# A change to a kernel

A Trainium2 kernel in Tile. Each change is traced through the code before it is run; then its result is given, and at the end why.

## The inputs

From the reference program:

~~~python
D_MODEL = 1024
BATCH = 1
SEQ = 256
DEPTH = 1
CHUNK = 64
Q_BLOCK = 128
EPS = 1e-6
MLA_HEADS = 8
MLA_NOPE = 64
MLA_ROPE = 32
MLA_QK = MLA_NOPE + MLA_ROPE
MLA_V = 64
MLA_Q_LORA = 384
MLA_KV_LORA = 256
ROPE_THETA = 10000.0
DIFF_HEADS = 4
DIFF_HEAD_DIM = 64
DIFF_V = 2 * DIFF_HEAD_DIM
REL_BUCKETS = 32
REL_MAX_DIST = 128
MIX_WIDTH = MLA_HEADS * MLA_V + DIFF_HEADS * DIFF_V
IN_WIDTHS = (MLA_Q_LORA, MLA_KV_LORA, MLA_ROPE,
             DIFF_HEADS * 2 * DIFF_HEAD_DIM, DIFF_HEADS * 2 * DIFF_HEAD_DIM, DIFF_HEADS * DIFF_V)
IN_WIDTH = sum(IN_WIDTHS)
IN_SPLITS = np.cumsum(IN_WIDTHS)[:-1].tolist()
N_GROUPS = 4
EXPERTS_PER_GROUP = 4
N_EXPERTS = N_GROUPS * EXPERTS_PER_GROUP
TOP_K = 2
D_EXPERT = 512
DEPTH_2 = 2
N_META = 16
CHUNK_2 = 128
PAD = CHUNK_2 - N_META
CONV_A_WIDTH = D_MODEL
CONV_A_K = 3
SSD_HEAD_DIM = 64
SSD_HEADS = D_MODEL // SSD_HEAD_DIM
SSD_INNER = SSD_HEADS * SSD_HEAD_DIM
SSD_GROUPS = 4
SSD_STATE = 128
SSD_CONV_K = 4
RET_HEADS = 4
def setup_inputs(seed=0):
    out = dict(first_inputs(seed))
    for name, value in second_inputs(seed + 1).items():
        if name != "x":
            out[name + "_2"] = value
    return out
def setup_inputs(seed=0):
    import zlib
    import numpy as np
    out = dict(_drawn_inputs(seed))
    spreads = {}
    factors = {'mla_cq_g': 8.0,
     'mla_ckv_g': 3.457,
     'mla_q_g': 7.144,
     'mla_k_g': 6.988,
     'diff_q_g': 4.896,
     'diff_k_g': 6.652,
     'b_rg': 22.204,
     'b_re': 45.457,
     'ssd_conv_b_2': 2.92,
     'ssd_norm_2': 31.898,
     'norm_ffn_post_2': 3.184,
     'diff_subln_g': 3.257,
     'norm_mix_post_2': 2.767}
    for name, (base, spread) in spreads.items():
        noise = np.random.default_rng([zlib.crc32(name.encode()), seed]).standard_normal(out[name].shape)
        drawn = base * np.exp(spread * noise) if base else spread * noise
        out[name] = __import__('jax').numpy.asarray(drawn.astype(out[name].dtype))
    for name, factor in factors.items():
        out[name] = (out[name] * factor).astype(out[name].dtype)
    return out
~~~

## The kernel

This version passes the check below. Parts that the changes do not touch are left out, as marked.

~~~python
import math
from contextlib import ExitStack
import numpy as np
import concourse.bass as bass
import concourse.bacc as bacc
import concourse.tile as tile
from concourse import mybir
from concourse._compat import with_exitstack
from concourse.bass_utils import run_bass_kernel_spmd as _run
F32 = mybir.dt.float32
F32R = mybir.dt.float32r
BF16 = mybir.dt.bfloat16
# ... lines 13 to 15 left out
AX = mybir.AxisListType
P = 128
D = 1024
KD = D // P
SEQ = 256
META = 16
T2 = SEQ + META
EPS = 1e-6
NEG = -1e30
NEXP = 16
# ... lines 26 to 58 left out
def _consts():
# ... lines 60 to 79 left out
    s32 = np.concatenate([-np.ones(16, f32), np.ones(16, f32)])
    k_sg = np.concatenate([np.ones(64, f32), s32, s32])
# ... lines 82 to 95 left out
    stri = (p[:, None] < p[None, :]).astype(f32)
    iota = np.ascontiguousarray(np.broadcast_to(np.arange(256, dtype=f32)[None, :], (P, 256)))
    cm = [("ident", ident), ("iota", iota), ("m_st", strict), ("m_ca", causal), ("m_c", m_c)]
    c1a = [("trig", trig), ("step", _rows(step)), ("thr", thrc), ("kblk", kblk)]
    c1b = [("blk64", blk64), ("o96", o96), ("o96b", o96b), ("ysum", ysum), ("stri", stri), ("m_att", m_att), ("first4", first4)]
    pos = (112 + np.arange(T2)).astype(f32)
# ... lines 102 to 105 left out
    for h in range(4):
        lg = np.log(1.0 - 2.0 ** (-5.0 - h))
        c = np.arange(T2)
# ... lines 109 to 114 left out
def pack(i):
# ... lines 116 to 119 left out
    o["metaT"] = np.ascontiguousarray(f["meta_2"].T.reshape(KD, P, META).transpose(1, 0, 2))
# ... lines 121 to 127 left out
    for n, nm in enumerate(("lambda_q1", "lambda_k1", "lambda_q2", "lambda_k2")):
# ... lines 129 to 141 left out
    for n, part in enumerate((parta, parts)):
        o["c1" + "ab"[n]] = _pack_cols(part, C1)
        C1.update({nm: (n,) + C1[nm] for nm, _ in part})
# ... lines 145 to 148 left out
    for l in range(2):
# ... lines 150 to 160 left out
        o7 = 3 * D + D + 2048
# ... lines 162 to 168 left out
    def mix(*ws):
        return np.stack([a.reshape(D, -1, P) for a in ws], axis=2).reshape(D, -1)
# ... lines 171 to 180 left out
    gu = np.stack([f["w_gate"][0], f["w_up"][0]], axis=1).reshape(NEXP, 2, 2, 4, P, 512)
    dn = f["w_down"][0].reshape(NEXP, 1, 4, P, 2, 512).transpose(0, 1, 4, 2, 3, 5)
    gud = [gu.reshape(NEXP, 4, 4, P, 512), dn.reshape(NEXP, 2, 4, P, 512)]
    o["w_moe"] = np.ascontiguousarray(np.concatenate(gud, axis=1).transpose(0, 1, 3, 2, 4)).reshape(NEXP, 6, P, 2048)
    for l in range(2):
        w = f["w_in_2"][l]
        at = np.cumsum([0, D, D, D, D, 2 * D, 16, D, D, D, D, D, D, D, 4 * D])
        ab, ac, ax, z, xbc, _, rq, rk, rv, rg, sq, sk, sv, gt = [w[:, at[j]:at[j + 1]] for j in range(14)]
        o[f"sb{l}"] = _chunks(np.concatenate([sv, mix(sq, sk)], axis=1), 2)
        def heads(*ws):
            return np.concatenate([a.reshape(D, 4, -1) for a in ws], axis=2).reshape(D, -1)
        o[f"ret{l}"] = _chunks(np.concatenate([rv, heads(rq, rk, rg)], axis=1), 2)
        o[f"ssd{l}"] = _chunks(heads(xbc[:, :D], xbc[:, D:D + 512], xbc[:, D + 512:], z), 2)
        o[f"cv{l}"] = _chunks(mix(ac, ax, ab), 2)
        o[f"gu{l}"] = np.concatenate([
            _chunks(mix(gt[:, n * D:(n + 1) * D], f["w_branch_2"][l, n]), 2) for n in (1, 3, 0, 2)], axis=0)
# ... lines 197 to 200 left out
        for n, (a, b) in enumerate(((0, 8), (8, 16), (16, 22))):
            o[f"fo{l}_{n}"] = np.ascontiguousarray(fo[:, :, :, a:b]).reshape(4, P, 2 * (b - a) * P)
    return o
@with_exitstack
def kernel_body(ctx, tc, a, out, dbg=None):
    nc = tc.nc
    ET = mybir.EngineType
    PS = bass.MemoryType.PSUM
    const = ctx.enter_context(tc.tile_pool(name="const", bufs=1))
    wp = ctx.enter_context(tc.tile_pool(name="wp", bufs=3))
    sp = ctx.enter_context(tc.tile_pool(name="sp", bufs=3))
    hp = ctx.enter_context(tc.tile_pool(name="hp", bufs=1))
    mp = ctx.enter_context(tc.tile_pool(name="mp", bufs=1))
    act = nc.scalar.activation
    V = nc.vector
    def mm(o, l, r, start, stop):
        nc.tensor.matmul(o, l, r, start=start, stop=stop, skip_group_check=True)
    def stt(o, in0, s, in1, op0, op1):
        V.scalar_tensor_tensor(o, in0, s, in1, op0, op1)
    def show(name, ap):
        if dbg is not None and name in dbg:
            nc.sync.dma_start(dbg[name], ap)
    hm_ = {tag: hp.tile([P, KD, T2], F32, name=tag, tag=tag) for tag in ("h", "m")}
    def hold(tag):
        return hm_[tag]
    def raw_in(src, w=2048):
        raw = wp.tile([P, 2048], F32, name="raw", tag="raw")
        nc.sync.dma_start(raw[:, :w], src)
        return raw
    def split(s, n_el, pool=None):
        wh = (pool or sp).tile([P, 1024], F32R, name="wh", tag="wh")
        wl = (pool or sp).tile([P, 1024], F32R, name="wl", tag="wl")
        act(wh[:, :n_el], s, AF.Copy)
        V.tensor_sub(wl[:, :n_el], s, wh[:, :n_el].bitcast(F32))
        return wh, wl
    def wstream(src, kt, per, n, first=None):
        unit = max(1, 8 // kt)
        def units():
            for ci in range(n):
                raw = first if ci == 0 and first is not None else raw_in(src[ci], per * kt * P)
                for u in range(0, per, unit):
                    nu = min(unit, per - u)
                    n_el = nu * kt * P
                    yield nu, split(raw[:, u * kt * P:u * kt * P + n_el], n_el)
        def wk(w_, m):
            return lambda k: w_[:, (m * kt + k) * P:(m * kt + k + 1) * P]
        for nu, (wh, wl) in units():
            for m in range(nu):
                yield wk(wh, m), wk(wl, m)
    def acc_fm(ps, wh, wl, kt, xh, xl, k0=0, start=True, stop=True, cols=None):
        c = cols or slice(0, P)
        for k in range(kt):
            mm(ps, wh(k)[:, c], xh[k0 + k], start and k == 0, False)
            mm(ps, wh(k)[:, c], xl[k0 + k], False, False)
        for k in range(kt):
            mm(ps, wl(k)[:, c], xh[k0 + k], False, stop and k == kt - 1)
    def tok_rows(pss, src, per, xh, xl):
        kt = len(xh)
        for c in range(kt // per):
            raw = raw_in(src[c], per * 512)
            for u in range(per // 2):
                wh, wl = split(raw[:, u * 1024:(u + 1) * 1024], 1024)
                for i in range(2):
                    k, f = c * per + u * 2 + i, slice(i * 512, i * 512 + 512)
                    for j, ps in enumerate(pss):
                        t = slice(j * P, (j + 1) * P)
                        mm(ps, xh[k][:, t], wh[:, f], k == 0, False)
                        mm(ps, xh[k][:, t], wl[:, f], False, False)
                        mm(ps, xl[k][:, t], wh[:, f], False, k == kt - 1)
                yield
    nc.scalar.preload_act_table_set("natural_log_exp_and_others")
    ident = const.tile([P, P], F32, name="ident")
    ones = const.tile([P, P], F32, name="ones")
    nc.gpsimd.memset(ones, 1.0)
    nones = const.tile([P, P], F32, name="nones")
    nc.gpsimd.memset(nones, -1.0)
    eps = const.tile([P, 1], F32, name="eps")
    nc.gpsimd.memset(eps, EPS)
    identb = const.tile([P, P], BF16, name="identb")
    def mk_hilo(pool, tag):
        def f(src, w):
            hi = pool.tile([P, T2], F32R, name=tag, tag=tag)[:, :w]
            lo = pool.tile([P, T2], F32R, name=tag, tag=tag)[:, :w]
            act(hi, src, AF.Copy)
            V.tensor_sub(lo, src, hi.bitcast(F32))
            return hi, lo
        return f
    def mk_rstd(scr):
        def f(ps, w, n, parts=P):
            r = scr(w, parts)
            act(r, ps, AF.Ln, scale=1.0 / n, bias=eps[:parts])
            act(r, r, AF.Exp, scale=-0.5)
            return r
        return f
    def sigm(scr, ps, w, eng=None):
        e = scr(w)
        act(e, ps, AF.Exp, scale=-1.0)
        (eng or V).tensor_scalar(e, e, 1e18, 1.0, ALU.min, ALU.add)
        act(e, e, AF.Ln)
        act(e, e, AF.Exp, scale=-1.0)
        return e
    mod = mp.tile([P, 48], F32, name="mod")
    cs = mp.tile([P, 8], F32, name="cs")
    cls = []
    for l in range(2):
# ... lines 306 to 312 stand in the diff
    hm = moe.enter_context(tc.tile_pool(name="hm", bufs=1))
    def hbig(n):
        return hm.tile([P, 1024], F32R, name=f"hb{n}", tag=f"hb{n}")
    front = ExitStack()
    fp = front.enter_context(tc.tile_pool(name="fp", bufs=1))
    fs = front.enter_context(tc.tile_pool(name="fs", bufs=8))
    fw = front.enter_context(tc.tile_pool(name="fw", bufs=2))
    f2 = front.enter_context(tc.tile_pool(name="f2", bufs=4))
    ff = front.enter_context(tc.tile_pool(name="ff", bufs=6))
    fb = front.enter_context(tc.tile_pool(name="fb", bufs=4))
    fa = front.enter_context(tc.tile_pool(name="fa", bufs=2))
    pg = front.enter_context(tc.tile_pool(name="pg", bufs=2, space=PS))
    py = front.enter_context(tc.tile_pool(name="py", bufs=4, space=PS))
    pn = front.enter_context(tc.tile_pool(name="pn", bufs=1, space=PS))
    pb = front.enter_context(tc.tile_pool(name="pb", bufs=1, space=PS))
    def scr(w, parts=P):
        return fs.tile([P, 384], F32, name="s", tag="s")[:parts, :w]
    def fsc(w, parts=P):
        return ff.tile([P, SEQ], F32, name="f", tag="f")[:parts, :w]
    def keep(tag, w=SEQ, dt=F32):
        return fp.tile([P, w], dt, name=tag, tag=tag)
    def psg(w=512):
        return pg.tile([P, 512], F32, name="g", tag="g")[:, :w]
    def psy(w=512):
        return py.tile([P, 512], F32, name="y", tag="y")[:, :w]
    def psn(w=512):
        return pn.tile([P, 512], F32, name="n", tag="n")[:, :w]
    def psb(w=512):
        return pb.tile([P, 512], F32, name="b", tag="b")[:, :w]
    def khilo(tag, src, w=SEQ, big=None):
        t = keep(big or tag, 2 * w, F32R)
        hi, lo = t[:, :w], t[:, w:]
        act(hi, src, AF.Copy)
        V.tensor_sub(lo, src, hi.bitcast(F32))
        return hi, lo
    def sumsq(srcs, w, sc_, lhs=None):
        ps = psn(w)
        for n, s in enumerate(srcs):
            q = sc_(w)
            act(q, s, AF.Square)
            mm(ps, lhs if lhs is not None else ones, q, n == 0, n == len(srcs) - 1)
        return ps
    rstd_f = mk_rstd(fsc)
    rstd_s = mk_rstd(scr)
    ct, cv = mp.tile([P, 8], F32, name="ct"), mp.tile([P, 8], F32, name="cv")
# ... lines 358 to 366 left out
    def ada_load(group, ci, pool=None):
        if pool is wp:
            raw = raw_in(a["w_ada"][group * 4 + ci])
        else:
            raw = fw.tile([P, 2048], F32, name="araw", tag="araw")
            nc.sync.dma_start(raw, a["w_ada"][group * 4 + ci])
        return raw.rearrange("p (m k c) -> p m k c", m=2, k=KD)
    def ada_pe(ps, rv, ci, m, first, k0=0):
# ... lines 375 to 377 left out
    def ada_v(rv, ms=slice(0, 2), k1_=KD, fill=lambda k: None):
        accu = fa.tile([P, 2, P], F32, name="accu", tag="accu")
        V.tensor_scalar(accu[:, ms], rv[:, ms, 0], cs[:, 0:1], None, ALU.mult)
        for k in range(1, k1_):
            fill(k)
            stt(accu[:, ms], rv[:, ms, k], cs[:, k:k + 1], accu[:, ms], ALU.mult, ALU.add)
# ... lines 384 to 395 left out
    def ada_end(ps, group):
# ... lines 397 to 400 left out
        s = slice(group * 8, group * 8 + 8)
        V.tensor_tensor(mod[:, s], cp, k1("b_ada")[:, s], ALU.add)
    def ada(group, eng):
        ps = psb(P)
        held = []
        first = True
        for n, (ci, e) in enumerate(eng):
            rv = ada_load(group, ci)
            if e is None:
# ... lines 410 to 412 left out
            else:
                held.append((ci, ada_v(rv) if e is V else ada_g(rv)))
            if n < 3:
                yield
        for n, (ci, accu) in enumerate(held):
# ... lines 418 to 421 left out
    def chain(*gs):
        for g in gs:
            yield from g
    def take(g, n):
        for _ in range(n):
            next(g, None)
# ... lines 428 to 430 left out
    def k1(n):
        i, s, w = C1[n]
        return c1[i][:, s:s + w]
    late = ((0, G_), (1, None), (2, V), (3, None))
    adas = chain(*[ada(n, late) for n in range(2, 5)])
    def ada_last():
        ps = psb(P)
# ... lines 438 to 444 left out
    sh1, sc1, g1, sh2, sc2, g2 = [mcol(n) for n in range(6)]
    thr = fp.tile([P, 64], F32, name="thr")
    bias = fp.tile([P, 384, 4], F32, name="bias")
    dpart = [mp.tile([P, 16], BF16, name=f"dp{n}") for n in range(3)]
    posf = fp.tile([P, 320], F32, name="posf")
    bpss = []
    def bias_add():
        done = len(bpss) - (1 if at[1] % 32 else 0)
        for n, bps in bpss[:done]:
            o = slice(n * 128, n * 128 + 128)
            V.tensor_tensor(bias[:, o], bps, k1("m_att")[:, o].unsqueeze(2).broadcast_to([P, 128, 4]), ALU.add)
# ... lines 456 to 459 left out
    def bias_sm(n):
        for _ in range(n):
            qt, kt = tiles[at[0] // 32]
            gk = kt * 32 + at[0] % 32
            sm = fb.tile([P, P], BF16, name="sm", tag="sm", bufs=13)
# ... lines 465 to 467 left out
    def bias_mm(n):
        for _ in range(n):
# ... lines 470 to 475 left out
            for n_, d in enumerate(dpart):
# ... lines 477 to 487 left out
    reg = ExitStack()
    reg.enter_context(tc.manual_schedule(engines={ET.PE, ET.DVE, ET.Activation, ET.Pool, ET.SP}))
    nc.sync.dma_start(cv, a["cv"])
    act(ct, cv, AF.Exp, scale=-1.0)
# ... lines 492 to 502 left out
    xall = hold("h")
    nc.sync.dma_start(xall[:, :, META:], a["xT"])
    x = [xall[:, k, META:] for k in range(KD)]
    r0 = [ada_load(0, 0, wp), ada_load(0, 1), ada_load(0, 2), ada_load(0, 3, wp)]
    raw0 = raw_in(a["w_in"][0])
    nc.sync.dma_start(c1[1], a["c1b"])
    iota = const.tile([P, SEQ], F32, name="iota")
    nc.sync.dma_start(iota, a["iota"])
    for l in range(2):
        nc.sync.dma_start(cls[l], a["cl"][l])
    nc.sync.dma_start(hold("h")[:, :, :META], a["metaT"])
# ... lines 514 to 516 left out
    mm(dps, k1("step")[:32], k1("relb")[:32], True, True)
# ... lines 518 to 521 left out
    V.tensor_scalar(thr, posf[:, SEQ:], k1("thr"), None, ALU.subtract)
    tr = k1("trig")
# ... lines 524 to 528 left out
    def angles():
# ... lines 530 to 532 left out
        for c in (p1, p2, p3):
            yield stt(ang, kf, -c, ang, ALU.mult, ALU.add)
# ... lines 535 to 538 left out
    def parts():
        delta = mp.tile([P, 4], F32, name="delta")
        yield V.tensor_copy(delta, dps)
        dblk = mp.tile([P, 4, 4], F32, name="dblk")
# ... lines 543 to 635 left out
    st = chain((wp0.pop(0) for _ in range(2)), wstream(a["w_in"][1:], KD, 2, 6))
# ... lines 637 to 655 left out
        ps = psg(SEQ)
# ... lines 657 to 661 left out
    def normed(tag, ts, n, cols):
        r = rstd_f(sumsq(ts, SEQ, fsc), SEQ, n)
        hs, ls = [], []
# ... lines 665 to 672 left out
    ps = psg(SEQ)
# ... lines 674 to 694 left out
        ps = psg(SEQ)
# ... lines 696 to 704 left out
        act(r, r, AF.Ln, scale=1.0 / 96, bias=eps)
        act(r, r, AF.Exp, scale=-0.5)
# ... lines 707 to 715 left out
    for _ in tok_rows(pss, a["w_uv"], 2, ckh, ckl):
# ... lines 717 to 719 left out
    def softmax_rows(s, o, scale):
        mx = fb.tile([P, 8], F32, name="mx", tag="mx")
        cut = (slice(0, 128), slice(128, 384))
        for n, c in enumerate(cut):
            V.tensor_reduce(mx[:, n:n + 1], s[:, c], AX.X, ALU.max)
        V.tensor_scalar(mx[:, 2:4], mx[:, 0:2], -scale, None, ALU.mult)
        for n, c in enumerate(cut):
            act(o[:, c], s[:, c], AF.Exp, scale=scale, bias=mx[:, 2 + n:3 + n], accum_out=mx[:, 4 + n:5 + n])
        V.reciprocal(mx[:, 6:8], mx[:, 4:6])
        return [(c, mx[:, 6 + n:7 + n]) for n, c in enumerate(cut)]
    def pT_of(pm):
        ps = psy(384)
# ... lines 732 to 734 left out
        act(t, ps, AF.Copy)
# ... lines 736 to 739 left out
    def mla_q():
        ps = psg().rearrange("p (i t) -> p i t", i=2)
        for i in range(2):
            acc_fm(ps[:, i], *next(st2), 3, cqh, cql, start=i == 0)
        q = fs2()
        act(q, ps, AF.Square)
        sps = psn().rearrange("p (i t) -> p i t", i=2)
        for i in range(2):
            mm(sps[:, i], k1("o96b" if i else "o96"), q[:, i], i == 0, True)
        r = fs2()
        act(r, sps, AF.Ln, scale=1.0 / 96, bias=eps)
        act(r, r, AF.Exp, scale=-0.5)
        t = keep(f"qp{len(qs) // 2}", 2 * SEQ)
        tv = t.rearrange("p (i t) -> p i t", i=2)
        for i in range(2):
            stt(tv[:, i], ps[:, i], k1("qg")[:, i:i + 1], r[:, i], ALU.mult, ALU.mult)
# ... lines 756 to 767 left out
    for h in range(8):
# ... lines 769 to 773 left out
        if h % 2:
            take(dproj, 1)
        else:
            take(adas, 1)
        take(dproj if h < 2 else adas, 2 if h in (3, 5) else 1)
# ... lines 779 to 787 left out
        if h % 2:
            f = scr(SEQ)
            act(f, ops, AF.Copy)
# ... lines 791 to 793 left out
    take(dproj, 12)
    take(biases, 24)
    bias_add()
    lq = mp.tile([64, 2], F32, name="lq")
    lm = k1("lam")[:64].rearrange("p (m n) -> p m n", n=2)
    V.tensor_tensor(lq, lm[:, :, 0], lm[:, :, 1], ALU.mult)
    lps = psn(2)
    mm(lps, ones[:64], lq, True, True)
    le = mp.tile([P, 2], F32, name="le")
    act(le, lps, AF.Exp)
    nlam = mp.tile([P, 1], F32, name="nlam")
    stt(nlam, le[:, 1:2], -(0.8 - 0.6), le[:, 0:1], ALU.add, ALU.subtract)
    def diff_a(h):
        pms = []
        for m in range(2):
            r_ = slice(64 * m, 64 * m + 64)
# ... lines 810 to 813 left out
            stt(u, s, 0.125, bias[:, :, h], ALU.mult, ALU.add)
# ... lines 815 to 817 left out
    xm = hold("m")
    def o_mla():
        st = wstream(a["w_oa"], 4, 4, 2)
        for m in range(KD):
            ps = psg(SEQ)
            acc_fm(ps, *next(st), 4, cat_h, cat_l)
            stt(xm[:, m, :SEQ], ps, g1[:, m:m + 1], x[m], ALU.mult, ALU.add)
            yield
    omla = o_mla()
    alast = ada_last()
    nxt = diff_a(0)
    for h in range(4):
# ... lines 830 to 832 left out
        take(alast, (2, 1, 1, 1)[h])
        take(omla, 2)
        for n in range(2):
            c, rd = r1[n]
            V.tensor_scalar(p1_[:, c], p1_[:, c], rd, nlam, ALU.mult, ALU.mult)
            stt(p0[:, c], p0[:, c], r0[n][1], p1_[:, c], ALU.mult, ALU.add)
        t = pT_of(p0)
        o = psy(SEQ)
        vs = slice(h * P, h * P + P)
# ... lines 842 to 846 left out
        stt(f, o, k1("subln"), r, ALU.mult, ALU.mult)
        act(f, f, AF.Copy, scale=0.8)
        hi, lo = khilo(f"od{h}", f, big=f"qp{h}")
        cat_h.append(hi)
        cat_l.append(lo)
    stt(colA[:, 8:], sc2, 1.0, k1("norm2"), ALU.add, ALU.mult)
    wr = k1("wr").rearrange("p (k e) -> p k e", e=20)
# ... lines 854 to 859 left out
    cb = mp.tile([P, 20], F32, name="cb")
    V.tensor_tensor(cb, cst, k1("bias20"), ALU.add)
    st = wstream(a["w_ob"], 4, 4, 2)
    nps = psn(SEQ)
    def logits(k):
        for j in range(2):
            mm(lg[:, j], x1[k][:, j * P:(j + 1) * P], wra[:, k], False, k == KD - 1)
    def squares(q, first, last):
        mm(nps, ones, q, first, last)
        for j in range(2):
            mm(ssp[:, j:j + 1], q[:, j * P:(j + 1) * P], ones[:, 0:1], False, last)
    qs_ = scr(SEQ)
    pre, ready = [], {}
    def early(n):
        ready[0, n // 2, n % 2] = split(pre[n // 2][:, n % 2 * 1024:n % 2 * 1024 + 1024], 1024)
    def o_diff():
        two = [(psg(SEQ), next(st)) for _ in range(2)]
        for ps, (wh, wl) in two:
            acc_fm(ps, wh, wl, 3, cat_h, cat_l, k0=4, stop=False)
        for ps, (wh, wl) in two:
            acc_fm(ps, lambda k: wh(3), lambda k: wl(3), 1, cat_h, cat_l, k0=7, start=False)
            yield ps
        for m in range(2, KD):
            ps = psg(SEQ)
            acc_fm(ps, *next(st), 4, cat_h, cat_l, k0=4)
            yield ps
    for m, ps in enumerate(o_diff()):
# ... lines 887 to 889 left out
        stt(t, ps, g1[:, m:m + 1], t, ALU.mult, ALU.add)
        q = scr(SEQ) if m else qs_
        act(q, t, AF.Square)
        if 0 < m < KD - 1:
            G_.tensor_tensor(qs_, qs_, q, ALU.add)
        x1.append(t)
        show(f"x1_{m}", t)
        if m == KD - 2:
            pre.extend(raw_in(a["w_moe"][0, c]) for c in range(3))
            early(0)
            early(1)
    ht = [[hbig(2 * q + i).rearrange("p (j c) -> p j c", j=2) for i in range(2)] for q in range(2)]
    reg = ExitStack()
    reg.enter_context(tc.manual_schedule(engines={ET.PE, ET.DVE, ET.Activation, ET.Pool}))
    take(alast, 1)
# ... lines 905 to 907 left out
    rs2 = mp.tile([P, 2], F32, name="rs2")
    act(rs2, ssp, AF.Ln, scale=1.0 / D, bias=eps)
    act(rs2, rs2, AF.Exp, scale=-0.5)
    rs = rstd_s(nps, SEQ, D)
    rt = mp.tile([P, 2, 20], F32, name="rt")
    for j in range(2):
        stt(rt[:, j], lg[:, j], rs2[:, j:j + 1], cb, ALU.mult, ALU.add)
    take(alast, 1)
    def h2(k, e):
        if e == "d":
            stt(x[k], x1[k], colA[:, 8 + k:9 + k], rs, ALU.mult, ALU.mult)
            V.tensor_scalar(x[k], x[k], sh2[:, k:k + 1], None, ALU.add)
        elif e == "p":
            G_.tensor_tensor(x[k], x1[k], rs, ALU.mult)
            G_.tensor_scalar(x[k], x[k], colA[:, 8 + k:9 + k], sh2[:, k:k + 1], ALU.mult, ALU.add)
        else:
            V.tensor_tensor(x[k], x1[k], rs, ALU.mult)
            act(x[k], x[k], AF.Identity, scale=colA[:, 8 + k:9 + k], bias=sh2[:, k:k + 1])
    def ht_gen():
        for g in range(2):
            for j in range(2):
                ps = psy()
                for k in range(4):
                    nc.tensor.transpose(ps[:, k * P:(k + 1) * P], x[g * 4 + k][:, j * P:(j + 1) * P], ident)
                hi, lo = ht[0][g][:, j], ht[1][g][:, j]
                last_hi.append(act(hi, ps, AF.Copy))
                V.tensor_sub(lo, ps, hi.bitcast(F32))
                yield
    last_hi = []
    hts = ht_gen()
    w = mp.tile([P, 2, 96], F32, name="rw")
    f4 = k1("first4").unsqueeze(1)
    def b4(c):
        return c.unsqueeze(len(c.shape)).broadcast_to(list(c.shape) + [4])
    def top(src, mxc, oh, tmp, tm):
        f = f4 if len(src.shape) == 3 else f4.unsqueeze(1)
        yield V.tensor_reduce(mxc, src, AX.X, ALU.max)
        yield V.tensor_tensor(tmp, src, b4(mxc), ALU.is_equal)
        yield V.tensor_tensor(tmp, tmp, f.broadcast_to(list(src.shape)), ALU.mult)
        yield V.tensor_reduce(tm, tmp, AX.X, ALU.max)
        yield V.tensor_tensor(oh, tmp, b4(tm), ALU.is_equal)
    def grp(n):
        return w[:, :, n:n + 16].rearrange("p j (g e) -> p j g e", g=4)
    g4, e16 = rt[:, :, 0:4], rt[:, :, 4:20].rearrange("p j (g e) -> p j g e", g=4)
    gm, tm, gsum = w[:, :, 0], w[:, :, 1], w[:, :, 2]
# ... lines 953 to 998 stand in the diff
        V.tensor_tensor(oh1, oh1, b4(v1), ALU.mult)
# ... lines 1000 to 1064 stand in the diff
                for u in range(2):
                    wh, wl = early.pop((e, c0 + c, u), None) or split(raw[:, u * 1024:(u + 1) * 1024], 1024, wr_)
# ... lines 1067 to 1089 stand in the diff
                nc.tensor.transpose(ps[:, i * P:(i + 1) * P], st["sg"][:, i * P:(i + 1) * P], ident)
            st["het"] = [e1.tile([P, 4, P], F32R, name=f"het{q}", tag=f"het{q}") for q in range(2)]
            pv = ps.rearrange("p (k s) -> p k s", k=4)
# ... lines 1093 to 1182 stand in the diff
    gn = ctx.enter_context(tc.tile_pool(name="gn", bufs=16))
    ga = ctx.enter_context(tc.tile_pool(name="ga", bufs=24))
    gy = ctx.enter_context(tc.tile_pool(name="gy", bufs=32))
    NB_ = T2 - P
    bs = ctx.enter_context(tc.tile_pool(name="bs", bufs=8))
    bf = ctx.enter_context(tc.tile_pool(name="bf", bufs=6))
    vp = ctx.enter_context(tc.tile_pool(name="vp", bufs=1))
    vt = vp.tile([P, 2, 1024], F32, name="vt")
    nc.sync.dma_start(vt.rearrange("p a b -> p (a b)"), a["ssd0"][0])
    xp = ctx.enter_context(tc.tile_pool(name="xp", bufs=2))
    c2p = ctx.enter_context(tc.tile_pool(name="c2p", bufs=1))
    pg2 = ctx.enter_context(tc.tile_pool(name="pg2", bufs=3, space=PS))
    py2 = ctx.enter_context(tc.tile_pool(name="py2", bufs=4, space=PS))
    pn2 = ctx.enter_context(tc.tile_pool(name="pn2", bufs=1, space=PS))
    def gen(w=T2):
        return ga.tile([P, T2], F32, name="a", tag="a")[:, :w]
    def scr(w, parts=P):
        return bs.tile([P, T2 + NB_], F32, name="s", tag="s")[:parts, :w]
    def fsc(w, parts=P):
        return bf.tile([P, T2], F32, name="f", tag="f")[:parts, :w]
    def psg(w=512):
        return pg2.tile([P, 512], F32, name="g", tag="g")[:, :w]
    def psy(w=512):
        return py2.tile([P, 512], F32, name="y", tag="y")[:, :w]
    def psn(w=512):
        return pn2.tile([P, 512], F32, name="n", tag="n")[:, :w]
    hilo_n = mk_hilo(gn, "n")
    hilo_y = mk_hilo(gy, "y")
    hilo_a = mk_hilo(ga, "a")
    rstd_s = mk_rstd(scr)
    rstd_f = mk_rstd(fsc)
    def sumsq(srcs, w, sc_):
        ps = psn(w)
        for n, s in enumerate(srcs):
            q = sc_(w)
            act(q, s, AF.Square)
            mm(ps, ones, q, n == 0, n == len(srcs) - 1)
        return ps
    def sumsq2(srcs, w):
        qs_ = [scr(w) for _ in srcs]
        for q, s in zip(qs_, srcs):
            act(q, s, AF.Square)
        nc.gpsimd.tensor_tensor(qs_[0], qs_[0], qs_[1], ALU.add)
        ps = psn(w)
        mm(ps, ones, qs_[0], True, True)
# ... lines 1228 to 1241 left out
    KA, KB, KC = slice(0, P), slice(P, 2 * P), slice(2 * P, T2)
    NB = T2 - P
    selc = c2p.tile([48, 16], F32R, name="selc")
    def layer(l, hs, rs=None):
        first = l == 0
        q0 = 0 if first else META
        TQ = T2 - q0
        tq = slice(q0, T2)
        oB, oC, W2 = P - q0, 2 * P - q0, TQ + NB
        cl = cls[l]
        def kc(n, m=None):
            s, w = C2[n]
            return cl[:, s:s + w] if m is None else cl[:, s + m:s + m + 1]
        if rs is None:
            rs = rstd_s(sumsq(hs, T2, scr), T2, D)
        xh, xl, xt = [], [], {}
        with tc.manual_schedule(engines={ET.DVE}):
            for k in range(KD + 2):
                if k < KD:
                    xt[k] = scr(T2)
                    stt(xt[k], hs[k], kc("nmp", k), rs, ALU.mult, ALU.mult)
                    xh.append(gn.tile([P, T2], F32R, name="n", tag="n"))
                    act(xh[k], xt[k], AF.Copy)
                if k >= 2:
                    xl.append(gn.tile([P, T2], F32R, name="n", tag="n"))
                    V.tensor_sub(xl[k - 2], xt.pop(k - 2), xh[k - 2].bitcast(F32))
        xhq = [t[:, tq] for t in xh]
        xlq = [t[:, tq] for t in xl]
        def proj(st, w=T2, q=False):
            ps = psg(w)
            acc_fm(ps, *next(st), KD, xhq if q else xh, xlq if q else xl)
            return ps
        def softplus(z, w, parts=P):
            u = scr(w, parts)
            act(u, z, AF.Abs)
            act(u, u, AF.Exp, scale=-1.0)
            act(u, u, AF.Ln, bias=1.0)
            o = scr(w, parts)
            stt(o, z, 0.0, u, ALU.max, ALU.add)
            return o
        ys = {}
        gst = wstream(a[f"gu{l}"], KD, 2, 32)
        merged = []
        mg_ = hold("m")
        def gated(n):
            last = n == 2
            yh, yl = [t[0] for t in ys[n]], [t[1] for t in ys[n]]
            for m in range(KD):
                pgt = proj(gst, TQ, True)
                sg = sigm(fsc, pgt, TQ)
                yield
                pu = psg(TQ)
                acc_fm(pu, *next(gst), KD, yh, yl)
                if n == 1:
                    t = mg_[:, m, :TQ]
                    V.tensor_tensor(t, sg, pu, ALU.mult)
                    merged.append(t)
                else:
                    V.tensor_tensor(sg, sg, pu, ALU.mult)
                    V.tensor_tensor(merged[m], merged[m], sg, ALU.add)
# ... lines 1302 to 1304 left out
        wdh = mp.tile([P, KD * 16], F32R, name="wdh", tag="wdh")
        wdl = mp.tile([P, KD * 16], F32R, name="wdl", tag="wdl")
        act(wdh, kc("wdt"), AF.Copy)
        V.tensor_sub(wdl, kc("wdt"), wdh.bitcast(F32))
        ea = mp.tile([16, 1], F32, name="ea", tag="ea")
        act(ea, kc("alog")[:16], AF.Exp)
        tmS = mp.tile([P, 2, 2, 16], F32, name="tmS", tag="tmS")
        tm0 = mp.tile([16, 32], F32, name="tm0", tag="tm0")
        nac = mp.tile([P, 32], F32, name="nac", tag="nac")
        acs = mp.tile([48, T2], F32R, name="acs", tag="acs")
        M0 = mp.tile([16, 16, 16], F32, name="M0", tag="M0")
        nac0 = mp.tile([16, 16], F32, name="nac0", tag="nac0")
# ... lines 1317 to 1320 left out
        def ssd_pre():
            if first:
                act(selc, k2("selc")[:48], AF.Copy)
            nc.gpsimd.memset(acs.bitcast(F32), 0.0)
            ps = psg(T2)
            acc_fm(ps[:16], lambda k: wdh[:, k * 16:(k + 1) * 16], lambda k: wdl[:, k * 16:(k + 1) * 16], KD, xh, xl, cols=slice(0, 16))
            dtr = scr(T2, 16)
            act(dtr, ps[:16], AF.Identity, bias=kc("dtb")[:16])
            dt = softplus(dtr, T2, 16)
            aa = scr(T2, 16)
# ... lines 1331 to 1334 left out
            for s, sl in enumerate((KA, KB)):
# ... lines 1336 to 1346 left out
            mm(ps[:, 16:32], ones, ams[0], False, True)
            V.tensor_scalar(nac, ps, -1.0, None, ALU.mult)
            ps = psy(T2)
            mm(ps[:16, KA], ams[0], k2("tri"), True, False)
            mm(ps[:16, KB], ams[1], k2("tri"), False, False)
            mm(ps[:16, KB], ams[0], ones, False, False)
            mm(ps[:16, KC], a0, tri16, False, False)
            for s in range(2):
                mm(ps[:16, KC], ams[s], ones[:, :16], False, s == 1)
            act(acs[0:16], ps[:16], AF.Copy)
            V.tensor_tensor(acs[32:48], ps[:16], acs[0:16].bitcast(F32), ALU.subtract)
# ... lines 1358 to 1361 left out
            mm(ps[:16, 0:256], ones[:16, :16], rt.rearrange("p h l -> p (h l)"), True, False)
# ... lines 1363 to 1366 left out
            act(M0, M0, AF.Exp)
            yield
        st1 = wstream(a[f"ssd{l}"], KD, 2, 12, vt.rearrange("p a b -> p (a b)") if first else None)
        def conv_silu(m):
            ps = proj(st1)
            u = fsc(T2)
            act(u, ps, AF.Identity, scale=kc("cw3", m), bias=kc("cb", m))
            for s in range(1, 4):
                stt(u[:, s:], ps[:, :T2 - s], kc(f"cw{3 - s}", m), u[:, s:], ALU.mult, ALU.add)
            sg = sigm(fsc, u, T2, nc.gpsimd)
            t = gen()
            nc.gpsimd.tensor_tensor(t, sg, u, ALU.mult)
            return t
        def gate_silu(st):
            ps = proj(st, TQ, True)
            t = gen(TQ)
            sg = sigm(fsc, ps, TQ)
            V.tensor_tensor(t, sg, ps, ALU.mult)
# ... lines 1385 to 1397 left out
        def ssd_mix(g):
            hsl = slice(g * 4, g * 4 + 4)
# ... lines 1400 to 1403 left out
            for s, sl in enumerate((KA, KB)):
# ... lines 1405 to 1463 left out
        def weave(main, side):
            for _ in main:
                next(side, None)
            for _ in side:
                pass
# ... lines 1469 to 1570 left out
        for _ in sb_proj(0):
# ... lines 1572 to 1604 left out
        def ret_proj(r):
            rq = yield from rope(TQ, tq, True)
            rk = yield from rope(T2, slice(0, T2), False)
            gs = []
# ... lines 1609 to 1612 left out
        def ret_mix(r):
            rq, rk, gs = ret.pop(r)
# ... lines 1615 to 1645 left out
        for _ in v_rows(st2, evac2):
            pass
        for _ in ret_proj(0):
# ... lines 1649 to 1652 left out
        st = wstream(a[f"cv{l}"], KD, 2, 12)
# ... lines 1654 to 1703 left out
        st = wstream(a[f"wo{l}"], KD, 2, 4)
# ... lines 1705 to 1726 left out
        st = wstream(a[f"fi{l}"], KD, 2, KFF)
        ah, al = [], []
        for m in range(KFF):
# ... lines 1730 to 1733 left out
            sg = sigm(fsc, g, TQ)
# ... lines 1735 to 1752 left out
    with tc.block(schedule_with_timeline_sim=True):
        hs = layer(0, hs, rs0)
        for k in range(KD):
            show(f"l0_{k}", hs[k])
        hs = layer(1, hs)
# ... lines 1758 to 1776 left out
~~~

## The check

Each version is built for the chip and then run in the instruction-level simulator with its race detector on. The run must end, and the outputs must be finite and agree with the reference within bounds. A version can fail by a data race, a semaphore race, a deadlock, NaN or inf, wrong values, a read of memory that it has not written, or a refusal by the build. The simulator fills memory that was never written with NaN and refuses most reads of bytes that still belong to an earlier tile. Tile gives a tile its slot at its first write; tiles of one tag take their slots in the order in which the code first writes them, while other ready work may be reordered; a deadlock over slots is found when the kernel is built.

## Change 1, to the kernel above

~~~diff
--- before.py
+++ after.py
@@ -306,7 +306,7 @@
         cl = mp.tile([P, a["cl"].shape[2]], F32, name=f"cl{l}")
         cls.append(cl)
     gate = mp.tile([P, 2, 16], F32, name="gate")
-    sel = mp.tile([P, 2, 16], F32, name="sel")
+    sel = mp.tile([P, 2, 4], F32, name="sel")
     cnt = mp.tile([1, 1], I32, name="cnt")
     x1 = []
     moe = ExitStack()
@@ -953,46 +953,36 @@
     ohg, tmp, gex, te = [w[:, :, 4 + 4 * n:8 + 4 * n] for n in range(4)]
     oh1, e2, oh2, tq = [grp(20 + 16 * n) for n in range(4)]
     v1, v2 = [w[:, :, 84 + 4 * n:88 + 4 * n] for n in range(2)]
-    cg, ce = top(g4, gm, ohg, tmp, tm), top(e16, v1, oh1, tq, te)
-    for n, _ in enumerate(cg):
-        next(ce)
+    h2(6, "p")
+    h2(7, "p")
+    for n, _ in enumerate(top(g4, gm, ohg, tmp, tm)):
         if n < 4:
             h2(n, "a")
-        else:
-            h2(6, "p")
-            h2(7, "p")
-    stt(e2, oh1, -3e38, e16, ALU.mult, ALU.add)
-    ce = top(e2, v2, oh2, tq, te)
+    pp = psg(12)
+    mm(pp[:, 0:4], k1("stri"), ohg[:, 0], True, True)
+    mm(pp[:, 4:8], k1("stri"), ohg[:, 1], True, False)
+    mm(pp[:, 4:8], ones, ohg[:, 0], False, True)
+    mm(pp[:, 8:12], ones, ohg[:, 0], True, False)
+    mm(pp[:, 8:12], ones, ohg[:, 1], False, True)
     h2(4, "d")
-    take(ce, 2)
-    V.tensor_tensor(gex, g4, b4(gm), ALU.subtract)
-    act(gex, gex, AF.Exp)
+    stt(sel, pp[:, 0:8].rearrange("p (j e) -> p j e", j=2), 1.0, ohg, ALU.add, ALU.mult)
     h2(5, "d")
-    take(ce, 3)
-    both = e2
-    V.tensor_tensor(both, oh1, oh2, ALU.add)
-    V.tensor_tensor(v2, v2, v1, ALU.subtract)
-    V.tensor_reduce(gsum, gex, AX.X, ALU.add)
-    msk = mp.tile([P, 2, 16], F32, name="msk")
-    V.tensor_tensor(msk.rearrange("p j (g e) -> p j g e", g=4), b4(ohg), both, ALU.mult)
-    act(v2, v2, AF.Exp)
-    take(alast, 1)
-    take(hts, 2)
-    pp = psg(48)
-    mm(pp[:, 0:16], k1("stri"), msk[:, 0], True, True)
-    mm(pp[:, 16:32], k1("stri"), msk[:, 1], True, False)
-    mm(pp[:, 16:32], ones, msk[:, 0], False, True)
-    mm(pp[:, 32:48], ones, msk[:, 0], True, False)
-    mm(pp[:, 32:48], ones, msk[:, 1], False, True)
-    stt(sel, pp[:, 0:32].rearrange("p (j e) -> p j e", j=2), 1.0, msk, ALU.add, ALU.mult)
     V.tensor_scalar(sel, sel, -1.0, None, ALU.add)
-    V.tensor_reduce(w[0:1, 0, 0:1], pp[0:1, 32:48], AX.X, ALU.max)
-    routed = V.tensor_copy(cnt, w[0:1, 0, 0:1])
-    take(hts, 2)
+    V.tensor_reduce(w[0:1, 0, 3:4], pp[0:1, 8:12], AX.X, ALU.max)
+    routed = V.tensor_copy(cnt, w[0:1, 0, 3:4])
+    take(hts, 4)
     take(alast, 8)
     reg.close()
     front.close()
     def gates():
+        take(top(e16, v1, oh1, tq, te), 5)
+        stt(e2, oh1, -3e38, e16, ALU.mult, ALU.add)
+        take(top(e2, v2, oh2, tq, te), 5)
+        V.tensor_tensor(gex, g4, b4(gm), ALU.subtract)
+        act(gex, gex, AF.Exp)
+        V.tensor_tensor(v2, v2, v1, ALU.subtract)
+        act(v2, v2, AF.Exp)
+        V.tensor_reduce(gsum, gex, AX.X, ALU.add)
         stt(v1, v2, 1.0, gsum.unsqueeze(2).broadcast_to([P, 2, 4]), ALU.add, ALU.mult)
         V.reciprocal(v1, v1)
         V.tensor_tensor(v2, v2, v1, ALU.mult)
@@ -1000,65 +990,66 @@
         V.tensor_tensor(oh2, oh2, b4(v2), ALU.mult)
         V.tensor_tensor(oh1, oh1, oh2, ALU.add)
         V.tensor_tensor(gate.rearrange("p j (g e) -> p j g e", g=4), b4(ohg), oh1, ALU.mult)
-    def experts(s0, pre, early):
+    hs = [hold("h")[:, k] for k in range(KD)]
+    rs0 = mp.tile([P, T2], F32, name="rs0")
+    def experts(s0, base, pre, early):
         mo = ExitStack()
         q = "r" if s0 else "e"
         e1 = mo.enter_context(tc.tile_pool(name=q + "1", bufs=1 if s0 else 2))
-        e2_ = mo.enter_context(tc.tile_pool(name=q + "2", bufs=2 if s0 else 3))
-        wr_ = mo.enter_context(tc.tile_pool(name=q + "w", bufs=1 if s0 else 5))
+        e2_ = mo.enter_context(tc.tile_pool(name=q + "2", bufs=2 if s0 else 4))
+        wr_ = mo.enter_context(tc.tile_pool(name=q + "w", bufs=1 if s0 else 4))
+        xr_ = mo.enter_context(tc.tile_pool(name=q + "x", bufs=1 if s0 else 2))
         pyb = mo.enter_context(tc.tile_pool(name=q + "y", bufs=1, space=PS))
         pge = mo.enter_context(tc.tile_pool(name=q + "g", bufs=3, space=PS))
-        pne = mo.enter_context(tc.tile_pool(name=q + "n", bufs=1, space=PS))
+        pne = mo.enter_context(tc.tile_pool(name=q + "n", bufs=3, space=PS))
         def esc(w=512):
             return e2_.tile([P, 512], F32, name="es", tag="es")[:, :w]
         def peg():
             return pge.tile([P, 512], F32, name="g", tag="g")
         def pen():
             return pne.tile([P, 512], F32, name="n", tag="n")
+        nraw = [0]
         def chunk(e, c):
-            if s0:
-                raw = wr_.tile([P, 2048], F32, name="raw", tag="raw")
-                nc.sync.dma_start(raw, a["w_moe"][e, c])
-                return raw
             if pre:
                 return pre.pop(0)
-            return raw_in(a["w_moe"][e, c])
-        yb = [pyb.tile([P, 2, SEQ], F32, name=f"yb{i}") for i in range(4)]
-        def gather(p):
-            G = e1.tile([P, 2, 2 * P], F32R, name="G", tag="G")
-            for i in range(2):
-                for j in range(2):
-                    V.tensor_scalar(G[:, j, i * P:(i + 1) * P], iota[:, s0:s0 + P], sel[:, j, 2 * p + i:2 * p + i + 1], None, ALU.is_equal)
-            if not s0 and p == 0:
+            if s0 or nraw[0] % (2 + 3) >= 3:
+                raw = xr_.tile([P, 2048], F32, name="raw", tag="raw")
+                nc.sync.dma_start(raw, a["w_moe"][e, c])
+            else:
+                raw = raw_in(a["w_moe"][e, c])
+            nraw[0] += 1
+            return raw
+        grp_ = [{} for _ in range(4)]
+        def gather(g):
+            st = grp_[g]
+            G = st["G"] = e1.tile([P, 2, P], F32R, name="G", tag="G")
+            for j in range(2):
+                V.tensor_scalar(G[:, j], iota[:, s0:s0 + P], sel[:, j, g:g + 1], None, ALU.is_equal)
+            if not s0 and g == 0:
                 gates()
-            xg = [e1.tile([P, KD, 2 * P], F32R, name=f"xg{q}", tag=f"xg{q}") for q in range(2)]
-            for i in range(2):
-                st = sts[2 * p + i]
-                st["G"] = G[:, :, i * P:(i + 1) * P]
-                st["xg"] = [t[:, :, i * P:(i + 1) * P] for t in xg]
+            xg = st["xg"] = [e1.tile([P, KD, P], F32R, name=f"xg{q}", tag=f"xg{q}") for q in range(2)]
             for q in range(2):
-                for m in range(4):
-                    ps = (peg if p == 0 and m % 2 else pen)().rearrange("p (f s) -> p f s", f=2)
-                    for f in range(2):
-                        k = m * 2 + f
+                for m in range(2):
+                    ps = pen().rearrange("p (f s) -> p f s", f=4)
+                    for f in range(4):
                         for j in range(2):
-                            mm(ps[:, f], ht[q][k // 4][:, j, k % 4 * P:(k % 4 + 1) * P], G[:, j], f == 0 and j == 0, j == 1)
-                    act(xg[q][:, m * 2:m * 2 + 2], ps, AF.Copy)
+                            mm(ps[:, f], ht[q][m][:, j, f * P:(f + 1) * P], G[:, j], f == 0 and j == 0, j == 1)
+                    act(xg[q][:, m * 4:m * 4 + 4], ps, AF.Copy)
                     yield
-        def place(e, st):
+        def place(g):
+            st = grp_[g]
             G = st["G"]
             ps = pen()
             for j in range(2):
                 nc.tensor.transpose(ps[:, j * P:(j + 1) * P], G[:, j].bitcast(F32), ident)
             for j in range(2):
-                mm(ps[:, 256:257], G[:, j].bitcast(F32), gate[:, j, e:e + 1], j == 0, j == 1)
-            GT = e1.tile([P, SEQ], F32R, name="GT", tag="GT", bufs=1 if s0 else 3)
+                mm(ps[:, 256:260], G[:, j].bitcast(F32), gate[:, j, 4 * g:4 * g + 4], j == 0, j == 1)
+            GT = st["GT"] = e1.tile([P, SEQ], F32R, name="GT", tag="GT")
             act(GT, ps[:, :SEQ], AF.Copy)
-            gs = e1.tile([P, 1], F32, name="gs", tag="gs", bufs=1 if s0 else 3)
-            V.tensor_copy(gs, ps[:, 256:257])
-            st["GT"], st["gs"] = GT, gs
-            yield
-        def gemm(ps, e, c0, nch, lhs, side=None):
+            gs = st["gs"] = e1.tile([P, 4], F32, name="gs", tag="gs")
+            V.tensor_copy(gs, ps[:, 256:260])
+            yield
+        def gemm(ps, e, c0, nch, lhs, side, start, stop):
             n = nch * 4
             for c in range(nch):
                 raw = chunk(e, c0 + c)
@@ -1067,23 +1058,25 @@
                     for i in range(2):
                         k = c * 4 + u * 2 + i
                         f = slice(i * 512, i * 512 + 512)
-                        mm(ps, lhs[0][:, k], wh[:, f], k == 0, False)
+                        mm(ps, lhs[0][:, k], wh[:, f], start and k == 0, False)
                         mm(ps, lhs[0][:, k], wl[:, f], False, False)
-                        mm(ps, lhs[1][:, k], wh[:, f], False, k == n - 1)
-                    if side is not None:
-                        next(side, None)
-        def gate_up(e, st, side=None):
+                        mm(ps, lhs[1][:, k], wh[:, f], False, stop and k == n - 1)
+                    next(side, None)
+        sts = [{} for _ in range(NEXP)]
+        def gate_up(e, side):
+            st, gr = sts[e], grp_[e // 4]
             g = peg()
-            gemm(g, e, 0, 2, st["xg"], side)
+            gemm(g, e, 0, 2, gr["xg"], side, True, True)
             sg = sigm(esc, g, 512)
             V.tensor_tensor(sg, sg, g, ALU.mult)
             yield
             u = peg()
-            gemm(u, e, 2, 2, st["xg"], st.get("side"))
-            V.tensor_tensor(sg, sg, u, ALU.mult)
+            gemm(u, e, 2, 2, gr["xg"], st["side"], True, True)
+            stt(sg, u, gr["gs"][:, e % 4:e % 4 + 1], sg, ALU.mult, ALU.mult)
             st["sg"] = sg
             yield
-        def het(e, st):
+        def het(e):
+            st = sts[e]
             yield
             ps = pen()
             for i in range(4):
@@ -1093,90 +1086,80 @@
             act(st["het"][0], pv, AF.Copy)
             V.tensor_sub(st["het"][1], pv, st["het"][0].bitcast(F32))
             yield
-        def down(e, st, side):
-            Y = [e1.tile([P, 1024], F32R, name=f"Y{q}", tag=f"Y{q}") for q in range(2)]
-            for i in range(2):
-                d = peg()
-                gemm(d, e, 4 + i, 1, st["het"], side)
-                f = slice(i * 512, i * 512 + 512)
-                act(Y[0][:, f], d, AF.Copy, scale=st["gs"])
-                stt(Y[1][:, f], d, st["gs"], Y[0][:, f].bitcast(F32), ALU.mult, ALU.subtract)
-            st["Y"] = Y
-        def scatter(e, st):
-            for m in range(KD):
-                for q in range(2):
-                    mm(yb[m // 2][:, m % 2], st["Y"][q][:, m * P:(m + 1) * P], st["GT"], e == 0 and m % 2 == 0 and q == 0,
-                       e == NEXP - 1 and q == 1)
-                if m % 2:
-                    yield
+        def down(e, side):
+            gr = grp_[e // 4]
+            if e % 4 == 0:
+                gr["d"] = [pyb.tile([P, 512], F32, name=f"d{i}", tag=f"d{i}") for i in range(2)]
+            if e % 4 == 3:
+                gr["Y"] = [e1.tile([P, 1024], F32R, name=f"Y{q}", tag=f"Y{q}", bufs=1) for q in range(2)]
+            for i, d in enumerate(gr["d"]):
+                gemm(d, e, 4 + i, 1, sts[e]["het"], side, e % 4 == 0, e % 4 == 3)
+                if e % 4 == 3:
+                    f = slice(i * 512, i * 512 + 512)
+                    act(gr["Y"][0][:, f], d, AF.Copy)
+                    V.tensor_sub(gr["Y"][1][:, f], d, gr["Y"][0][:, f].bitcast(F32))
+        def scatter(g):
+            st = grp_[g]
+            for m in range(4):
+                ps = pen().rearrange("p (f s) -> p f s", f=2)
+                for f in range(2):
+                    k = 2 * m + f
+                    for q in range(2):
+                        mm(ps[:, f], st["Y"][q][:, k * P:(k + 1) * P], st["GT"], f == 0 and q == 0, q == 1)
+                for f in range(2):
+                    k = 2 * m + f
+                    t = hs[k][:, META:]
+                    stt(t, ps[:, f], g2[:, k:k + 1], base[k] if g == 0 else t, ALU.mult, ALU.add)
+                yield
         def run(g):
             for _ in g:
                 pass
-        sts = [{} for _ in range(NEXP)]
+        def chain(*gs):
+            for g in gs:
+                yield from g
+        none = iter(())
         if s0:
             for e in range(NEXP):
-                if e % 2 == 0:
-                    run(gather(e // 2))
-                run(place(e, sts[e]))
-                run(gate_up(e, sts[e]))
-                run(het(e, sts[e]))
-                down(e, sts[e], None)
-                run(scatter(e, sts[e]))
+                if e % 4 == 0:
+                    run(gather(e // 4))
+                    run(place(e // 4))
+                sts[e]["side"] = none
+                run(gate_up(e, none))
+                run(het(e))
+                down(e, none)
+                if e % 4 == 3:
+                    run(scatter(e // 4))
         else:
-            def weave(*gs):
-                for g in gs:
-                    next(g, None)
-                    yield
             run(gather(0))
-            none = iter(())
             for e in range(NEXP + 1):
                 here, prev = e < NEXP, e > 0
-                th = het(e - 1, sts[e - 1]) if prev else none
-                pl = place(e, sts[e]) if here else none
-                w = weave(th, th, none, pl)
+                w = chain(het(e - 1) if prev else none, place(e // 4) if here and e % 4 == 0 else none)
                 if here:
-                    gu = gate_up(e, sts[e], w)
+                    gu = gate_up(e, w)
                     next(gu)
                 run(w)
-                if e % 2 == 0:
-                    ga_ = gather(e // 2 + 1) if e + 2 < NEXP else none
+                ga_ = gather(e // 4 + 1) if e % 4 == 3 and e + 1 < NEXP else none
                 if prev:
-                    w = weave(none, ga_, none, ga_)
-                    down(e - 1, sts[e - 1], w)
-                    run(w)
-                sc_ = scatter(e - 1, sts[e - 1]) if prev else none
-                w = weave(sc_, ga_, sc_, ga_) if prev else weave(ga_, ga_, ga_, ga_)
+                    down(e - 1, ga_)
+                w = chain(scatter(e // 4 - 1) if prev and e % 4 == 0 else none, ga_)
                 if here:
                     sts[e]["side"] = w
                     next(gu)
                 run(w)
-                if e % 2:
-                    run(ga_)
-                run(sc_)
-        mo.bank = pen
-        return yb, mo
+        qp = mo.enter_context(tc.tile_pool(name=f"q{s0}", bufs=2))
+        ps = pen()[:, :T2]
+        for k in range(KD):
+            q = qp.tile([P, T2], F32, name="q", tag="q")
+            act(q, hs[k], AF.Square)
+            mm(ps, ones, q, k == 0, k == KD - 1)
+        act(rs0, ps, AF.Ln, scale=1.0 / D, bias=eps)
+        act(rs0, rs0, AF.Exp, scale=-0.5)
+        mo.close()
+    with tc.issue_after(routed.ins), tc.issue_after(last_hi[-1].ins):
+        experts(0, x1, pre, ready)
     over = nc.values_load(cnt[0:1, 0:1], min_val=0, max_val=SEQ)
-    with tc.issue_after(routed.ins), tc.issue_after(last_hi[-1].ins):
-        yb, mo = experts(0, pre, ready)
-    hs = [hold("h")[:, k] for k in range(KD)]
-    rs0 = mp.tile([P, T2], F32, name="rs0")
-    def add_moe(s0, base, yb, mo):
-        with ExitStack() as ex:
-            qp = ex.enter_context(tc.tile_pool(name=f"q{s0}", bufs=4))
-            for k in range(KD):
-                t = hs[k][:, META:]
-                stt(t, yb[k // 2][:, k % 2], g2[:, k:k + 1], base[k], ALU.mult, ALU.add)
-            ps = mo.bank()[:, :T2]
-            for k in range(KD):
-                q = qp.tile([P, T2], F32, name="q", tag="q")
-                act(q, hs[k], AF.Square)
-                mm(ps, ones, q, k == 0, k == KD - 1)
-            act(rs0, ps, AF.Ln, scale=1.0 / D, bias=eps)
-            act(rs0, rs0, AF.Exp, scale=-0.5)
-        mo.close()
-    add_moe(0, x1, yb, mo)
     with tc.If(over > P):
-        add_moe(P, [t[:, META:] for t in hs], *experts(P, None, {}))
+        experts(P, [t[:, META:] for t in hs], None, {})
     moe.close()
     for k in range(KD):
         show(f"b1_{k}", hs[k])
~~~

### Trace

1. Diff in order.
   - `sel` shrinks to `[P,2,4]`.
   - Routing: `top` runs on groups only before the count. `h2(6)` and `h2(7)` move ahead. `pp` is 12 columns of a `psg` bank. The maximum goes to `w[0:1,0,3:4]`. `msk` goes, and one `take(alast, 1)` goes.
   - `gates()` gains both expert `top` calls and the exponentials.
   - Pools: `e1` holds half-width `G` and `xg`; `e2_` has 4 bufs, `wr_` 4, new `xr_` 2. PSUM is `d0`, `d1`, 3 `g`, 3 `n`.
   - `chunk` alternates pools. `gather`, `place`, `scatter` work per group; `gate_up` applies the gate; `down` accumulates four experts.
   - The residual and norm move inside `experts`. `values_load` moves after it.

2. Group ranks. Does `pp` keep its sums when `start` clears a bank?
   - `mm(pp[:, 0:4], ..., True, True)` is one finished matmul. The start on 4:8 clears bits, not data, and its second matmul finds its own bits set.
   - The start on 8:12 comes after 4:8 is complete. The Trainium skill's PSUM page says `first_mm` clears only bits over the bank, so the earlier columns stay readable.
   - `sel` becomes (rank+1)*ohg-1: the rank in the chosen group, -1 elsewhere. Both halves of 256 tokens are covered, since 4:8 adds `ones` times `ohg[:,0]`.

3. Column 3 of `w`. `gm`, `tm`, `gsum` are columns 0 to 2 and `ohg` starts at 4, so column 3 is free. The old target, column 0, is `gm`, which `gates` now reads later in `V.tensor_tensor(gex, g4, b4(gm), ...)`; the move protects it. `tensor_reduce` and the `stt` for `sel` each have a single PSUM input, legal on VectorE.

4. Fixed order under `manual_schedule`. Pool runs `h2(6)`, `h2(7)`, needing `rs`, made earlier. ACT runs the `act` of each `h2(0..3)`, after its multiply on DVE. PE runs `pp` after `ohg`, then the transposes. DVE runs `h2(4)`, `sel`, `h2(5)`, the count, then the `lo` subtractions. Every producer precedes its consumer, so no cycle over data appears. `take(alast, ...)` falls from 16 calls in all to 15; `ada_last`'s body is left out, so whether 15 drains it is not shown.

5. `gates()` now. Five `next` calls execute all five operations of `top`. `oh1`, `e2`, `oh2`, `v1`, `v2`, `te`, `tq` are disjoint parts of `w`, an `mp` tile; `rt` is `mp` too. `v1`=1/((1+exp(v2-v1))*gsum) as before. `gate` is written before `place(0)` reads it.

6. `top` also reads `f4 = k1("first4").unsqueeze(1)`, now after `front.close()`. Does `c1` outlive `front`?
   - Its allocation is left out. Printed bytes before the change: const 2820, wp 24576, sp 24576, hp 17408, hm 16384, e1 64524, e2 6144, wr 40960, q 4352; sum 201744 of about 212992. That leaves 11248 for `mp`, and little for `c1`, so a `front` pool is quite possible.
   - If so, the tile's release depends on all accessors, and `gates` needs no new tile: only `w`, `rt`, `gate`, `first4`. DVE is no longer manually ordered there, so it can run before `G` gets a slot. This stays the open risk; no printed line makes it a failure.

7. Space after: e1 is G 2048, xg 16384, GT 2048, gs 32, het 8192, Y 8192 = 36896; e2 8192; wr 32768; xr 16384; q 2176. Total with the rest is 182180, below the old 201744. PSUM: 2+3+3 = 8 banks.

8. `gather(0)`. `pen()` viewed `[P,4,128]`; f=0, j=0 starts; f=1..3 find clear bits and overwrite, then add j=1. `ht[q][m][:, j, f*P:...]` is chunk k=4m+f, matching `xg[q][:, m*4:m*4+4]`. Four yields, each completing a bank.

9. `place`. Transposes fill 0:256; the start at 256:260 clears bits only. `gs` is `[P,4]`, column e%4 being expert 4g+e%4. Could `stt(sg, u, gr["gs"]...)` come first? At e=0, the side steps of the first `next(gu)` complete `place(0)`, before the second `next(gu)`. Closed by those side steps.

10. First trips. e=0: gate half with `place(0)` at its side; `sts[0]["side"] = w`; up half. e=1: `het(0)` beside gate; `down(0)` starts `d0`, `d1` with k=0 only. e=2, 3: `down(1)`, `down(2)` add without start. At e=3, `ga_ = gather(1)` runs beside `down(2)`, whose four side steps cover its four banks before the up half. `xg` has two slots, and group 0's is still read by e=3's up half.

11. e=4: `place(1)` beside gate; `down(3)` stops the group and fills `Y`; `scatter(0)` runs beside the up half. `GT` has two slots, so `GT` of group 0 survives. `Y` has one slot, next written in `down(7)` at e=8, after `scatter(0)`. `d0`/`d1` slots are reused in `down(4)` at e=5, after Y's readers in code order. e=16: `het(15)`, `down(15)`, `scatter(3)`; `here` is false, so no missing expert is touched.

12. Raw buffers. `pre` supplies three `wp` tiles for chunks 0 to 2 of expert 0; `early` keys (0,0,0) and (0,0,1) match. Then `nraw` 0, 1, 2 use `wp`, 3 and 4 use `xr_`, exactly their buf counts.

13. Linear algebra. The gate scales `sg` before `down`, which is linear, so summing four experts in `d` and scattering once is equal. Unused slots have zero rows. `scatter` starts at f=0, q=0 only; f=1 overwrites on clear bits.

14. Residual. Does writing `hs` destroy needed data? `hs[k][:, META:]` held modulated `x[k]`, last read by the `ht` transposes, on which Tile orders the write. `base[k]` is `x1` for g=0, then `t`. META columns hold `metaT`. Squares follow all scatters.

15. Overflow. A group of more than 128 makes `over > P`; the pass with s0=128 uses `iota[:, 128:256]` and adds onto `hs`. Sequential order with single buffers: place, experts, scatter finish before the next `gather`. `max_val=SEQ` bounds a group count of at most 256. `values_load` reads `cnt` after `routed`.

16. Weighing. Banks, slots, generators and algebra hold. The riskiest access is `first4` in `gates` after `front.close()`; it rests on an unseen allocation and on releases that wait for every accessor. The forecast is a pass, with that as the main doubt.

Verdict before the run: it passes the check (chance of passing: 61 in 100).

### Result

The version passed the check.

## Why change 1 passed

A near version produced NaN or inf:

~~~text
NonfiniteError: rw_2829 has 4 nonfinite elements, 0.390625%
~~~

From that version to this one:

~~~diff
--- before.py
+++ after.py
@@ -969,6 +969,6 @@
     h2(5, "d")
     V.tensor_scalar(sel, sel, -1.0, None, ALU.add)
-    V.tensor_reduce(w[0:1, 0, 0:1], pp[0:1, 8:12], AX.X, ALU.max)
-    routed = V.tensor_copy(cnt, w[0:1, 0, 0:1])
+    V.tensor_reduce(w[0:1, 0, 3:4], pp[0:1, 8:12], AX.X, ALU.max)
+    routed = V.tensor_copy(cnt, w[0:1, 0, 3:4])
     take(hts, 4)
     take(alast, 8)
~~~

The weak point is where the count's maximum is written. `gm` is column 0 of `w`. The old order read it first: `V.tensor_tensor(gex, g4, b4(gm), ALU.subtract)` stood before the reduce into `w[0:1, 0, 0:1]`, on the same engine. The change moves that subtraction into `gates()`, after the count. The version stays right because the maximum now goes to `w[0:1, 0, 3:4]`, between `gsum` (column 2) and `ohg` (from column 4), which no view uses.

The near version kept `w[0:1, 0, 0:1]`. Partition 0, j=0 then has a token count, at least 64 for 256 tokens over four groups, in place of its largest group logit. The four exponentials of logit minus count likely underflow to 0 (a gap of 64 alone would not do it, since exp(-64) is about 1.6e-28, so the gap here must be larger); then `gsum` is 0, `v1` is 0 and `V.reciprocal(v1, v1)` gives inf. The message fits: 4 elements at 0.390625% means 1024 elements, the size of `v1` (128 × 2 × 4), and 4 is one partition, one j. The tile name `rw` is that of `w`. Ordering cannot save such a reuse: the write is properly ordered before the read, and the value is still the wrong one. That rule comes from the code; the message shows its effect.

On a chip. No chip run of this version is shown, and a pass in the simulator leaves that open.

The trace in hindsight. Step 3 decided it: it names column 0 as `gm`, the later read in `gates`, and column 3 as free, which is the near version's fault. The "single buffers" of step 15 leaves out `e2_`, which has two in that pass, and the `g` and `n` banks, which have three each. Recounted: the byte sums 201744 and 182180, the 15 remaining `alast` calls, eight PSUM banks and the `nraw` cycle of three and two all hold.

Step 16 named `first4` as the riskiest access and did not mention `gm`. Step 6 rested on the left-out allocation of `c1`, and step 4 on the left-out body of `ada_last`; the pass settles both for this build. Whether the overflow branch of step 15 ran is not shown.

To carry over. When a read is moved later, list every write to the same columns of a shared scratch tile that now comes before it, including one-element scratch writes; correct ordering does not protect a value that has been overwritten.
